# A change to a kernel

A Trainium2 kernel in raw Bass. Each change is traced through the code before it is run; then its result is given, and at the end why.

## The inputs

From the reference program:

~~~python
D_MODEL = 1024
BATCH = 1
SEQ = 256
DEPTH = 1
ML_HEADS = 4
ML_HEAD_DIM = 256
ML_W = ML_HEADS * ML_HEAD_DIM
ML_CHUNK = 64
SC_W = D_MODEL
CONV_K = 3
SB_HEADS = 16
SB_HEAD_DIM = 64
SB_W = SB_HEADS * SB_HEAD_DIM
SB_BLOCK = 128
N_BRANCH = 3
D_FF = 4 * D_MODEL
EPS = 1e-6
SPLIT_SIZES = (ML_W, ML_W, ML_W, ML_W, ML_HEADS, ML_HEADS,
               SC_W, SC_W, SC_W,
               SB_W, SB_W, SB_W,
               D_MODEL, D_MODEL, D_MODEL)
N_IN = sum(SPLIT_SIZES)
LRU_WIDTH = D_MODEL // 4
LRU_BLOCKS = 4
LRU_BLOCK_W = LRU_WIDTH // LRU_BLOCKS
LRU_CONV = 4
LRU_C = 8.0
GLA_HEADS = 4
GLA_DV = (D_MODEL // 4) // GLA_HEADS
GLA_DK = GLA_DV // 2
GLA_GATE_RANK = 16
GLA_TAU = 16.0
GLA_CHUNK = 64
MOBA_HEADS = 8
MOBA_DH = (D_MODEL // 2) // MOBA_HEADS
MOBA_BLOCK = 256
MOBA_TOPK = 3
MOBA_Q_CHUNK = 128
REL_BUCKETS = 32
REL_MAX_DIST = 128
D_FF_2 = -(-8 * D_MODEL // (3 * 256)) * 256
GLA_QK_W = GLA_HEADS * GLA_DK
GLA_V_W = GLA_HEADS * GLA_DV
RMS_EPS = 1e-6
def setup_inputs(seed=0):
    out = dict(first_inputs(seed))
    for name, value in second_inputs(seed + 1).items():
        if name != "x":
            out[name + "_2"] = value
    return out
def setup_inputs(seed=0):
    import zlib
    import numpy as np
    out = dict(_drawn_inputs(seed))
    spreads = {}
    factors = {'ml_norm_g': 4.042,
     'post_mix_norm_2': 3.472,
     'pre_ffn_norm_2': 3.398,
     'post_ffn_norm_2': 17.692,
     'lru_conv_b_2': 2.773,
     'lru_ba_2': 64.0,
     'lru_bx_2': 58.444,
     'gla_gate_b_2': 8.0,
     'gla_norm_2': 5.184,
     'rel_bias_2': 2.998}
    for name, (base, spread) in spreads.items():
        noise = np.random.default_rng([zlib.crc32(name.encode()), seed]).standard_normal(out[name].shape)
        drawn = base * np.exp(spread * noise) if base else spread * noise
        out[name] = __import__('jax').numpy.asarray(drawn.astype(out[name].dtype))
    for name, factor in factors.items():
        out[name] = (out[name] * factor).astype(out[name].dtype)
    return out
~~~

## The kernel

This version passes the check below. Parts that the changes do not touch are left out, as marked.

~~~python
from contextlib import ExitStack
import concourse.bass as bass
import concourse.mybir as mybir
F32 = mybir.dt.float32
F32R = mybir.dt.float32r
ALU = mybir.AluOpType
ACT = mybir.ActivationFunctionType
AX = mybir.AxisListType
P = 128
T = 256
TT = T // P
D = 1024
KD = D // P
NG = 512
UK = 4
EPS = 1e-6
MASKED = -1e30
ML_H, ML_D = 4, 256
# ... lines 19 to 28 left out
LRU_W, LRU_TAPS, LRU_C = 256, 4, 8.0
GLA_H, GLA_DK, GLA_DV, GLA_RANK, GLA_CHUNK, GLA_TAU = 4, 32, 64, 16, 64, 16.0
MB_H, MB_D = 8, 64
# ... lines 32 to 34 left out
C2_LRU = 0
# ... lines 36 to 42 left out
GELU_C = 2.0 * (2.0 / 3.141592653589793) ** 0.5
# ... lines 44 to 54 left out
def plan_groups():
# ... lines 56 to 73 left out
    halves("out", "w_out", 0, "xT", "tok")
    for j in range(D_FF // NG):
        g.append((f"up{j}", "w_up", [(j * NG, NG)], KD, "xT", "feat"))
# ... lines 77 to 84 stand in the diff
    g.append(("mqk1", w2, [(C2_MQ + 2 * P, 2 * P), (C2_MK + 2 * P, 2 * P)], KD, "xT", "feat"))
    halves("mix", "w_out_2", 0, "y2T", "tok")
# ... lines 87 to 90 left out
GROUPS = plan_groups()
G_AT = {grp[0]: n for n, grp in enumerate(GROUPS)}
UNITS = [(n, k, min(UK, grp[3] - k)) for n, grp in enumerate(GROUPS) for k in range(0, grp[3], UK)]
# ... lines 94 to 110 left out
def reads_before(n, eng):
    return sum(eng in readers(GROUPS[m][0]) for m in range(n + 1))
# ... lines 113 to 115 left out
TURN_AT = {}
_b = 0
for _name, _k, _ in TURNS:
    TURN_AT[_name] = _b
# ... lines 120 to 122 left out
U_IF = 1
# ... lines 124 to 130 stand in the diff
        return (stack or ctx).enter_context(nc.sbuf_tensor(name, shape, dt))
# ... lines 132 to 139 left out
    tok = sb("tok", [P, TT, D])
# ... lines 141 to 204 left out
    two = ExitStack()
    y2T_hi = sb("y2T_hi", [P, KD, T], F32R, stack=two)
    y2T_lo = sb("y2T_lo", [P, KD, T], F32R, stack=two)
    gain_b = sb("gain_b", [P, D], stack=two)
# ... lines 209 to 212 left out
    mixed = sb("mixed", [P, TT, D], stack=area)
    area.close()
    LC = LRU_W // P
# ... lines 216 to 223 stand in the diff
    mb_inv = sb("mb_inv", [P, MB_H, TT], stack=two)
    GD = GLA_H * GLA_DV
    gv = sb("gv", [P, TT, GD + GLA_RANK], stack=two)
    gqk = sb("gqk", [P, 2, T], stack=two)
# ... lines 228 to 231 left out
    gla = sb("gla", [P, 6, T], stack=two)
# ... lines 233 to 240 left out
    lruT = sb("lruT", [P, 2 * LC, T + LRU_TAPS - 1], stack=two)
# ... lines 242 to 245 left out
    M = [ctx.enter_context(nc.psum_tensor(f"m{i}", [P, NG], F32)) for i in range(4)]
    landed = [sem(f"landed{i}") for i in range(LANDS)]
    x_in, rows_in, con_in, small_in, gain_in, late_in = (
        sem(n) for n in ("x_in", "rows_in", "con_in", "small_in", "gain_in", "late_in"))
    tab_out, copies_out, bias_in, stored = (sem(n) for n in ("tab_out", "copies_out", "bias_in", "stored"))
    hi_ready, lo_ready, units_done = sem("hi_ready"), sem("lo_ready"), sem("units_done")
    read_act, read_dve = sem("read_act"), sem("read_dve")
    turned, turn_hi, turn_lo = sem("turned"), sem("turn_hi"), sem("turn_lo")
    sq_act, sq_dve, rstd_ready = sem("sq_act"), sem("sq_dve"), sem("rstd_ready")
    norm_act, norm_dve = sem("norm_act"), sem("norm_dve")
    act_step, dve_step, pool_step = sem("act_step"), sem("dve_step"), sem("pool_step")
# ... lines 257 to 271 left out
    mb_s, mb_logit, mb_max_ready, mb_e, mb_pt, mb_p, mb_av, mb_y = (
        sem(n) for n in ("mb_s", "mb_logit", "mb_max_ready", "mb_e", "mb_pt", "mb_p", "mb_av", "mb_y"))
    g_sets, glr_turned, glr_ready, g_gate, g_ln, g_min, g_cum, g_exp, g_qk, g_at, g_atc, g_atm = (
        sem(n) for n in ("g_sets", "glr_turned", "glr_ready", "g_gate", "g_ln", "g_min", "g_cum", "g_exp",
                         "g_qk", "g_at", "g_atc", "g_atm"))
    kl_turned, kl_ready, g_kv, g_state, g_o, g_osq, g_oss, g_rs, g_y, g_sig = (
        sem(n) for n in ("kl_turned", "kl_ready", "g_kv", "g_state", "g_o", "g_osq", "g_oss", "g_rs", "g_y",
                         "g_sig"))
    l_conv, l_gates, l_sig, l_exp, l_m2, l_mult, l_y, l_hi, l_lo, l_gin, l_gel, l_lam, l_sp, l_spn = (
# ... lines 281 to 290 left out
    def _(sp):
# ... lines 292 to 296 left out
        def load(u):
            n, k, m = UNITS[u]
            _, weight, segs, *_ = GROUPS[n]
            if u >= LANDS:
                sp.wait_ge(lo_ready, u - LANDS + 1)
            at = 0
# ... lines 303 to 308 left out
        for u in range(NU):
            load(u)
            if u == 0:
                sp.dma_start(w_if[:], dram["w_in"][:, C_IF:C_IF + 2 * ML_H].rearrange(
                    "(k p) n -> p k n", p=P)).then_inc(small_in, 16)
                sp.dma_start(b_if[:], dram["b_if"].to_broadcast([P, 2 * ML_H])).then_inc(small_in, 16)
                sp.dma_start(hot[:], dram["hot"]).then_inc(small_in, 16)
                sp.dma_start(sel[:], dram["sel"]).then_inc(small_in, 16)
                sp.dma_start(rel33[0:BUCKETS, :], dram["rel_bias_2"]).then_inc(small_in, 16)
            if u == 2:
                sp.wait_ge(tab_ready, 1)
                sp.dma_start(by_distance.rearrange("a (h j) -> (a h) j", h=MB_H), tab[:]).then_inc(tab_out, 16)
            if u == SB0:
                sp.wait_ge(tab_out, 16)
                sp.dma_start(by_query, by_distance.to_broadcast([P, MB_H * 2 * T])).then_inc(copies_out, 16)
            if u == FIRST_U["up1"]:
                sp.wait_ge(turn_lo, TURN_AT["merged"] + 4)
                sp.wait_ge(turn_hi, TURN_AT["merged"] + 4)
                sp.dma_start(gain_a[:], dram["norm_final_g"].to_broadcast([P, D])).then_inc(gain_in, 16)
            if u == B2 + 1:
                sp.wait_ge(x_done, 1)
                sp.dma_start(gw2[:], dram["gla_gate_w2_2"]).then_inc(late_in, 16)
                for i, name in enumerate(("lru_wa_2", "lru_wx_2")):
# ... lines 332 to 338 stand in the diff
                sp.dma_start(bias[:, :, 0:P], bass.AP(by_query.tensor, T - 1, [[row, P], [2 * T, MB_H], [1, P]])
                             ).then_inc(bias_in, 16)
                sp.dma_start(bias[:, :, P:3 * P],
                             bass.AP(by_query.tensor, T - 1 - P, [[row, P], [2 * T, MB_H], [1, T]])
# ... lines 343 to 354 stand in the diff
        def lhs_of(act):
            return {"xT": (xT_hi, xT_lo), "ysbT": (ysbT_hi, ysbT_lo), "ymlT": (ymlT_hi, ymlT_lo),
                    "yscT": (yscT_hi, yscT_lo), "aT": (aT_hi, aT_lo), "y2T": (y2T_hi, y2T_lo),
                    "a2T": (a2T_hi, a2T_lo)}[act]
        def turned_ready(stage, tiles):
            pe.wait_ge(turn_hi, TURN_AT[stage] + (tiles + 1) // 2)
            pe.wait_ge(turn_lo, TURN_AT[stage] + (tiles + 1) // 2)
        def wait_operand(name, act, k1):
# ... lines 363 to 379 left out
            elif k1 <= 2 * LC:
                pe.wait_ge(l_hi, 1)
                pe.wait_ge(l_lo, 1)
# ... lines 383 to 389 stand in the diff
            w, s = width(n), u % PARTS
            if k0 == 0 and n >= 2:
                for eng, seen in (("act", read_act), ("dve", read_dve)):
                    if eng in readers(GROUPS[n - 2][0]):
                        pe.wait_ge(seen, reads_before(n - 2, eng))
            pe.wait_ge(hi_ready, u + 1)
# ... lines 396 to 403 stand in the diff
                    for t in range(TT):
                        to = acc[:, n % 2, t, 0:w]
                        ts = slice(t * P, (t + 1) * P)
                        mm(to, xh[:, k0 + k, ts], whi[:, s, k, 0:w], start=first, stop=False)
                        mm(to, xh[:, k0 + k, ts], wlo[:, s, k, 0:w], start=False, stop=False)
                        last = mm(to, xl[:, k0 + k, ts], whi[:, s, k, 0:w], start=False, stop=end)
                else:
                    for c in range(w // P):
                        to = acc[:, n % 2, c // 2, (c % 2) * T:(c % 2 + 1) * T]
                        cs = slice(c * P, (c + 1) * P)
                        mm(to, whi[:, s, k, cs], xh[:, k0 + k, :], start=first and c % 2 == 0, stop=False,
                           skip_group_check=True)
                        mm(to, whi[:, s, k, cs], xl[:, k0 + k, :], start=False, stop=False,
                           skip_group_check=True)
                        last = mm(to, wlo[:, s, k, cs], xh[:, k0 + k, :], start=False, stop=end,
                                  skip_group_check=True)
            last.then_inc(units_done, 1)
        def turn(stage, src, col0=0, bank=0):
            _, kk, _ = [s for s in TURNS if s[0] == stage][0]
            if TURN_AT[stage]:
                pe.wait_ge(turn_hi, TURN_AT[stage])
                pe.wait_ge(turn_lo, TURN_AT[stage])
            for b in range(kk // 2):
                for i in range(2):
                    for t in range(TT):
                        k = 2 * b + i
                        last = nc.tensor.transpose(M[bank + b][:, (i * TT + t) * P:(i * TT + t + 1) * P],
                                                   src[:, t, col0 + k * P:col0 + (k + 1) * P], ident)
                last.then_inc(turned, 1)
# ... lines 433 to 483 left out
        def if_cols():
            pe.wait_ge(scans_ready, 1)
            for i, row in enumerate((i_row, bm_row)):
                for t in range(TT):
                    at = (i * TT + t) * ML_H
# ... lines 489 to 491 left out
        def ml_scores(h):
            s, b = M[2 * (h % 2)], M[2 * (h % 2) + 1]
            if h < 2:
                pe.wait_ge(sb_a, SB_H)
                pe.wait_ge(sb_y, SB_H)
                pe.wait_ge(read_dve, reads_before(G_AT["mlv1"], "dve"))
# ... lines 498 to 505 left out
        def ml_values(h):
# ... lines 507 to 514 left out
            mm(b[:, T + 1:T + 2], w[:, P:T], ones, start=True, stop=False)
# ... lines 516 to 526 stand in the diff
            mm(s[:, 0:P], q[:, 0:P], k[:, 0:P], start=True, stop=True)
            mm(s[:, P:3 * P], q[:, P:T], k, start=True, stop=True).then_inc(mb_s, 1)
        def mb_turn(h):
            pe.wait_ge(mb_e, h + 1)
# ... lines 531 to 542 stand in the diff
            mm(o[:, MB_D:2 * MB_D], p[:, T:3 * P], mbv[:, 1, v], start=False, stop=True).then_inc(mb_av, 1)
        def gla_rank():
            pe.wait_ge(read_dve, reads_before(G_AT["gv"], "dve"))
            pe.wait_ge(turn_hi, TURN_AT["gla"])
            pe.wait_ge(turn_lo, TURN_AT["gla"])
            for t in range(TT):
                last = nc.tensor.transpose(M[0][0:GLA_RANK, t * P:(t + 1) * P], gv[:, t, GD:GD + GLA_RANK], ident)
            last.then_inc(glr_turned, 1)
        def gla_gate():
            pe.wait_ge(late_in, LATE)
            pe.wait_ge(glr_ready, 1)
# ... lines 554 to 559 stand in the diff
                    hs = slice(h * GLA_DK, (h + 1) * GLA_DK)
                    last = mm(M[h][:, ts], kd[hs, ts], qd[hs, ts], start=True, stop=True)
            last.then_inc(g_at, 1)
        def gla_keys():
            pe.wait_ge(g_atc, 1)
            for t in range(TT):
                last = nc.tensor.transpose(M[3][:, t * P:(t + 1) * P], kl[:, t * P:(t + 1) * P], ident)
# ... lines 567 to 573 stand in the diff
                          start=True, stop=True)
            last.then_inc(g_kv, 1)
        def gla_values():
# ... lines 577 to 588 left out
                              skip_group_check=True)
# ... lines 590 to 596 stand in the diff
                        bs = slice(64 * b, 64 * b + 64)
                        last = mm(M[2 * i + b][bs, c * T:(c + 1) * T], wab[bs, i, c, :], lw[bs, 0, c, :],
                                  start=True, stop=True)
            last.then_inc(l_gates, 1)
# ... lines 601 to 605 left out
        mm(M[1][0:MB_H, :], rel33[:, :], hot[:, :], start=True, stop=True).then_inc(tab_done, 1)
        pe.wait_ge(vecs_ready, 1)
# ... lines 608 to 622 stand in the diff
            if name == "out0" and first_k:
                pe.wait_ge(read_dve, reads_before(G_AT["psc1"], "dve"))
                turn("merged", tok)
            if name == "up0" and first_k:
                norm_turn("h2", 2)
            if name == "gv" and first_k:
# ... lines 629 to 635 stand in the diff
                if_rows()
# ... lines 637 to 650 left out
            if u == TURN_SB:
                pe.wait_ge(sb_y, SB_H)
                pe.wait_ge(ml_y, ML_H)
                turn("ysb", tok)
            if u == TURN_ML:
# ... lines 656 to 688 stand in the diff
        activate = nc.scalar.activation
        def link(ins):
            steps[0] += 1
            ins.then_inc(act_step, 1)
            act.wait_ge(act_step, steps[0])
        def split(u):
# ... lines 695 to 701 left out
            activate(whi[:, u % PARTS, 0:m, 0:w], land[:, u % LANDS, 0:m, 0:w], ACT.Copy).then_inc(hi_ready, 1)
        def square(j, src):
            activate(tok[:, 0, :], src[:, 0, :], ACT.Square, accum_out=squares[:, j, 0:1]).then_inc(sq_act, 1)
        def scale(j, src, count):
            act.wait_ge(rstd_ready, j + 1)
            activate(tok[:, 0, :], src[:, 0, :], ACT.Copy, scale=rstd[:, j, 0:1]).then_inc(norm_act, 1)
        def turn_split(stage, hi, k_to=0, bank=0):
            _, kk, gain = [s for s in TURNS if s[0] == stage][0]
            for b in range(kk // 2):
                act.wait_ge(turned, TURN_AT[stage] + b + 1)
                if gain is None:
                    last = activate(hi[:, k_to + 2 * b:k_to + 2 * b + 2, :],
                                    M[bank + b][:, :].rearrange("p (k t) -> p k t", k=2), ACT.Copy)
# ... lines 715 to 721 stand in the diff
            act.wait_ge(units_done, LAST_U[name] + 1)
# ... lines 723 to 741 left out
        def ml_squares(h):
# ... lines 743 to 746 left out
            last.then_inc(ml_ss, 1)
# ... lines 748 to 754 stand in the diff
        def mb_weights(h):
            act.wait_ge(mb_pt, h + 1)
            if h >= 2:
                act.wait_ge(mb_av, h - 1)
            activate(mbp[:, h % 2], M[2][:, 0:3 * P], ACT.Copy).then_inc(mb_p, 1)
        def gla_logs():
# ... lines 761 to 764 left out
            activate(gla[:, 0], gla[:, 0], ACT.Ln, bias=1.0).then_inc(g_ln, 1)
        def gla_exps():
            act.wait_ge(g_cum, 1)
            activate(gla[:, 3], gla[:, 1], ACT.Exp).then_inc(g_exp, 1)
            activate(gla[:, 4], gla[:, 1], ACT.Exp, scale=-1.0).then_inc(g_exp, 1)
            activate(gla[:, 5], gla[:, 2], ACT.Exp).then_inc(g_exp, 1)
# ... lines 771 to 780 left out
        def lru_log():
            lam = vecs[:, V_AT["lru_lambda_2"]:V_AT["lru_lambda_2"] + LC]
            link(activate(lamb[:, 0], lam, ACT.Abs))
            activate(lamb[:, 1], lamb[:, 0], ACT.Exp, scale=-1.0).then_inc(l_lam, 1)
        def lru_sigmoids():
            act.wait_ge(l_gates, 1)
            for i, (at, name) in enumerate(((1, "lru_ba_2"), (2, "lru_bx_2"))):
                for c in range(LC):
                    for b in range(2):
                        bs = slice(64 * b, 64 * b + 64)
                        last = activate(lw[bs, at, c, :], M[2 * i + b][bs, c * T:(c + 1) * T], ACT.Sigmoid,
# ... lines 792 to 798 stand in the diff
            for c in range(LC):
                activate(lw[:, 3, c, :], lw[:, 1, c, :], ACT.Exp, scale=lamb[:, 6, c:c + 1])
            for c in range(LC):
                last = activate(lw[:, 4, c, :], lw[:, 1, c, :], ACT.Tanh, scale=lamb[:, 7, c:c + 1])
            last.then_inc(l_exp, 1)
        def lru_root():
            act.wait_ge(l_m2, 1)
            activate(lw[:, 4], lw[:, 6], ACT.Sqrt).then_inc(l_mult, 1)
# ... lines 807 to 817 stand in the diff
        activate(w_if_hi[:], w_if[:], ACT.Copy).then_inc(if_hi, 1)
        scale(0, x_tok, 1)
        act.wait_ge(tab_done, 1)
        activate(tab[:, :], M[1][0:MB_H, :], ACT.Copy).then_inc(tab_ready, 1)
        split(0)
        act.wait_ge(vecs_ready, 1)
        turn_split("x", xT_hi)
        split(1)
        for u in range(NU):
# ... lines 827 to 832 stand in the diff
                link(activate(e_row[:, :], f_row[:, :], ACT.Abs))
                link(activate(e_row[:, :], e_row[:, :], ACT.Exp, scale=-1.0))
                activate(e_row[:, :], e_row[:, :], ACT.Ln, bias=1.0).then_inc(e_ready, 1)
            if u == U_IF + 6:
                act.wait_ge(cols_turned, 1)
                act.wait_ge(c_ready, 1)
                activate(floor_col[:].rearrange("p t h -> p (t h)"), M[2][:, TT * ML_H:2 * TT * ML_H], ACT.Exp,
                         scale=-1.0).then_inc(floor_ready, 1)
# ... lines 841 to 850 left out
            if ends and name[:3] == "mlo":
                j = int(name[3])
                product_done(name)
                activate(mlo[:, :, j * NG:(j + 1) * NG], acc[:, n % 2], ACT.Exp, scale=-1.0).then_inc(read_act, 1)
            if ends and name[:3] in ("gsb", "gml", "gsc"):
                product_done(name)
                if name != "gsb0":
                    act.wait_ge(read_dve, reads_before(n - 1, "dve"))
                activate(gate[:], acc[:, n % 2], ACT.Sigmoid).then_inc(read_act, 1)
# ... lines 860 to 863 left out
            if ends and name[:3] == "scb":
                j = int(name[3])
                act.wait_ge(read_dve, reads_before(n, "dve"))
                activate(yscT_hi[:, 4 * j:4 * j + 4, :], conv[:], ACT.Copy).then_inc(ysc_hi, 1)
            if ends and name == "psc1":
                turn_split("merged", xT_hi)
            if ends and name == "out1":
                act.wait_ge(read_dve, reads_before(n, "dve"))
# ... lines 872 to 882 left out
            if ends and name == "down1":
                act.wait_ge(read_dve, reads_before(n, "dve"))
                square(2, x_tok)
                act.wait_ge(x_done, 1)
# ... lines 887 to 919 stand in the diff
                act.wait_ge(x_done, 2)
                square(5, x_tok)
                scale(5, x_tok, 4)
                turn_split("h4", xT_hi)
            if ends and name[:2] == "gu":
                j = int(name[2:])
                product_done(name)
                activate(sig2[:, j % 2, :], acc[:, n % 2, 0, :], ACT.Sigmoid).then_inc(sig2_ready, 1)
                act.wait_ge(read_dve, reads_before(n, "dve"))
                activate(a2T_hi[:, 2 * j:2 * j + 2, :].rearrange("p a b -> p (a b)"), act2[:, j % 2, :],
                         ACT.Copy).then_inc(act2_hi, 1)
            if ends and name == "dn1":
                act.wait_ge(read_dve, reads_before(n, "dve"))
                square(6, mixed)
    @block.vector
    def _(dve):
        v = nc.vector
        steps = [0]
        def link(ins):
            steps[0] += 1
            ins.then_inc(dve_step, 1)
            dve.wait_ge(dve_step, steps[0])
# ... lines 942 to 953 left out
        def scale(j, src):
            dve.wait_ge(rstd_ready, j + 1)
            v.tensor_scalar(tok[:, 1, :], src[:, 1, :], rstd[:, j, 1:2], None, ALU.mult).then_inc(norm_dve, 1)
        def turn_split(stage, hi, lo, k_to=0, bank=0):
            _, kk, gain = [s for s in TURNS if s[0] == stage][0]
            for b in range(kk // 2):
                dve.wait_ge(turn_hi, TURN_AT[stage] + b + 1)
                ks = slice(k_to + 2 * b, k_to + 2 * b + 2)
                if gain is None:
                    last = v.tensor_tensor(lo[:, ks, :], M[bank + b][:, :].rearrange("p (k t) -> p k t", k=2),
                                           hi[:, ks, :].bitcast(F32), ALU.subtract)
# ... lines 965 to 971 stand in the diff
        def product_done(name):
            dve.wait_ge(units_done, LAST_U[name] + 1)
        def sb_softplus(h):
            dve.wait_ge(sb_log, h + 1)
            w = sbw[:, h % 2]
            v.scalar_tensor_tensor(out=w, in0=M[h % 2][:, 0:3 * P], scalar=0.0, in1=w, op0=ALU.max,
                                   op1=ALU.add).then_inc(sb_t, 1)
# ... lines 979 to 1001 left out
        def conv_taps(j):
            for tap in reversed(range(CONV_K)):
                for i in range(4):
# ... lines 1005 to 1009 left out
                    else:
                        last = v.scalar_tensor_tensor(out=conv[:, i, :], in0=z, scalar=w, in1=conv[:, i, :],
                                                      op0=ALU.mult, op1=ALU.add)
                link(last)
        def mb_logits(h):
# ... lines 1015 to 1023 stand in the diff
            v.tensor_scalar(mb_max[:, h, :], mb_max[:, h, :], -1.0, None, ALU.mult).then_inc(mb_max_ready, 1)
        def mb_result(h):
            dve.wait_ge(mb_av, h + 1)
# ... lines 1027 to 1033 stand in the diff
            v.tensor_copy(glrT[:, :], M[0][0:GLA_RANK, 0:T]).then_inc(glr_ready, 1)
        def gla_cumulative():
            b = vecs[:, V_AT["gla_gate_b_2"]:V_AT["gla_gate_b_2"] + 1]
            dve.wait_ge(g_ln, 1)
            link(v.tensor_scalar(gla[:, 1], M[1][:, 0:T], b, 0.0, ALU.add, ALU.min))
            link(v.tensor_tensor(gla[:, 1], gla[:, 1], gla[:, 0], ALU.subtract))
            link(v.tensor_scalar(gla[:, 2], gla[:, 1], 1.0 / GLA_TAU, None, ALU.mult))
            dve.wait_ge(g_sets, 1)
            link(v.tensor_tensor_scan(gla[:, 1], gnew, gla[:, 2], 0.0, ALU.mult, ALU.add))
            cum = gla[:, 1].rearrange("p (n c) -> p n c", c=GLA_CHUNK)
            last = cum[:, :, GLA_CHUNK - 1:GLA_CHUNK].to_broadcast([P, T // GLA_CHUNK, GLA_CHUNK])
            v.tensor_tensor(gla[:, 2].rearrange("p (n c) -> p n c", c=GLA_CHUNK), last, cum,
# ... lines 1046 to 1051 stand in the diff
            v.tensor_tensor(kl, gqk[:, 1, :], gla[:, 5], ALU.mult).then_inc(g_qk, 1)
        def gla_keys():
            dve.wait_ge(kl_turned, 1)
            v.tensor_copy(kl_tok[:].rearrange("p t c -> p (t c)"), M[3][:, 0:T]).then_inc(kl_ready, 1)
# ... lines 1056 to 1068 left out
        def gla_result():
# ... lines 1070 to 1072 left out
            v.tensor_reduce(gss[:, 0, :], gsq, AX.X, ALU.add).then_inc(g_oss, 1)
# ... lines 1074 to 1078 left out
        def lru_decay():
            dve.wait_ge(l_lam, 1)
            e, w, w2, s = lamb[:, 1], lamb[:, 2], lamb[:, 3], lamb[:, 4]
# ... lines 1082 to 1095 left out
        def lru_conv():
            dve.wait_ge(g_sets, 1)
            dve.wait_ge(read_dve, reads_before(G_AT["lru"], "dve"))
            for tap in reversed(range(LRU_TAPS)):
                for c in range(LC):
                    r = V_AT["lru_conv_w_2"] + tap * LC + c
                    w, x = vecs[:, r:r + 1], lruT[:, c, tap:tap + T]
                    if tap == LRU_TAPS - 1:
                        last = v.tensor_scalar(lw[:, 0, c, :], x, w, None, ALU.mult)
                    else:
                        last = v.scalar_tensor_tensor(out=lw[:, 0, c, :], in0=x, scalar=w, in1=lw[:, 0, c, :],
                                                      op0=ALU.mult, op1=ALU.add)
                link(last)
            for c in range(LC):
                r = V_AT["lru_conv_b_2"] + c
# ... lines 1111 to 1119 stand in the diff
            link(v.tensor_scalar(q, p, 1.0, None, ALU.add))
            link(v.reciprocal(q, q))
            link(v.scalar_tensor_tensor(out=m2, in0=p, scalar=2.0, in1=q, op0=ALU.mult, op1=ALU.mult))
# ... lines 1123 to 1145 stand in the diff
                link(v.scalar_tensor_tensor(out=mixed[:, t, :], in0=mixed[:, t, :], scalar=rstd[:, j, t:t + 1],
                                            in1=gain[:, :], op0=ALU.mult, op1=ALU.mult))
# ... lines 1148 to 1162 left out
        for u in range(NU):
            n = UNITS[u][0]
# ... lines 1165 to 1170 stand in the diff
                v.tensor_tensor(if_tok[:], M[3][:, 0:TT * 2 * ML_H].rearrange("p (t c) -> p t c", t=TT),
                                b_if[:].unsqueeze(1).to_broadcast([P, TT, 2 * ML_H]), ALU.add).then_inc(if_ready, 1)
# ... lines 1173 to 1198 left out
            if ends and name[:3] in ("sbq", "sbk", "mlq", "mlk"):
# ... lines 1200 to 1203 left out
                v.tensor_scalar(to[:, 4 * j:4 * j + 4, :].rearrange("p a b -> p (a b)"), flat, by, None,
                                ALU.mult).then_inc(read_dve, 1)
# ... lines 1206 to 1250 left out
            if ends and name[:3] in ("psb", "pml", "psc"):
# ... lines 1252 to 1257 left out
                else:
                    link(v.tensor_tensor(gated[:], acc[:, n % 2], gate[:], ALU.mult))
                    v.tensor_tensor(m, m, gated[:], ALU.add).then_inc(read_dve, 1)
            if ends and name == "psc1":
                turn_split("merged", xT_hi, xT_lo)
            if ends and name[:3] == "out" or ends and name[:4] == "down":
# ... lines 1264 to 1266 left out
                v.tensor_tensor(x, acc[:, n % 2], x, ALU.add).then_inc(read_dve, 1)
            if ends and name == "out1":
                dve.wait_ge(read_dve, reads_before(n, "dve"))
# ... lines 1270 to 1272 left out
            if ends and name[:2] == "up":
                j = int(name[2:])
                dve.wait_ge(relu_ready, j + 1)
                v.scalar_tensor_tensor(out=relu2[:, j % 2, :], in0=flat, scalar=0.0, in1=relu[:, j % 2, :],
                                       op0=ALU.max, op1=ALU.mult).then_inc(read_dve, 1)
                dve.wait_ge(read_dve, reads_before(n, "dve"))
# ... lines 1279 to 1282 left out
            if ends and name == "down1":
                dve.wait_ge(read_dve, reads_before(n, "dve"))
                square(2, x_tok)
                dve.wait_ge(rstd_ready, 3)
                dve.wait_ge(gain_in, 16)
# ... lines 1288 to 1291 left out
                dve.wait_ge(x_done, 1)
# ... lines 1293 to 1321 stand in the diff
                    qk = mbqk[:, int(name[3])].rearrange("p c t -> p (c t)")
                    v.tensor_scalar(qk[:, 0:NG], acc[:, n % 2, 0, :], MB_D ** -0.5, None, ALU.mult)
# ... lines 1324 to 1326 left out
                elif name == "lru":
                    last = v.tensor_copy(lruT[:, :, LRU_TAPS - 1:], flat.rearrange("p (a b) -> p a b", b=T))
                else:
# ... lines 1330 to 1343 stand in the diff
                v.tensor_copy(mixed[:, :, j * NG:(j + 1) * NG], acc[:, n % 2]).then_inc(read_dve, 1)
# ... lines 1345 to 1351 stand in the diff
                scale(5, x_tok)
                turn_split("h4", xT_hi, xT_lo)
            if ends and name[:2] == "gu":
# ... lines 1355 to 1357 left out
                v.tensor_tensor(act2[:, j % 2, :], acc[:, n % 2, 1, :], sig2[:, j % 2, :],
                                ALU.mult).then_inc(read_dve, 1)
# ... lines 1360 to 1362 left out
                                ALU.subtract).then_inc(act2_lo, 1)
# ... lines 1364 to 1370 stand in the diff
        g = nc.gpsimd
        steps = [0]
        def link(ins):
            steps[0] += 1
            ins.then_inc(pool_step, 1)
            pool.wait_ge(pool_step, steps[0])
# ... lines 1377 to 1416 left out
        link(g.affine_select(out=gattn[:], in_=gattn[:], pattern=[[0, GLA_H], [0, TT], [1, P]],
                             compare_op=ALU.is_ge, fill=0.0, base=0, channel_multiplier=-1))
# ... lines 1419 to 1450 left out
def kernel(**inputs):
# ... lines 1452 to 1467 left out
    dram = {name: nc.dram_tensor("in_" + name, a.shape, F32, kind="ExternalInput").ap() for name, a in arrays.items()}
# ... lines 1469 to 1472 left out
~~~

## The check

Each version is built for the chip and then run in the instruction-level simulator with its race detector on. The run must end, and the outputs must be finite and agree with the reference within bounds. A version can fail by a data race, a semaphore race, a deadlock, NaN or inf, wrong values, a read of memory that it has not written, or a refusal by the build. The simulator fills memory that was never written with NaN and refuses most reads of bytes that still belong to an earlier tile.

## Change 1, to the kernel above

~~~diff
--- before.py
+++ after.py
@@ -77,8 +77,8 @@
     halves("down", "w_down", 0, "aT", "tok", KF)
     w2 = "w_in_2"
     g.append(("gv", w2, [(C2_GV, GLA_H * GLA_DV + GLA_RANK)], KD, "xT", "tok"))
+    g.append(("lru", w2, [(C2_LRU, 2 * LRU_W)], KD, "xT", "feat"))
     g.append(("gqk", w2, [(C2_GQ, 2 * P)], KD, "xT", "feat"))
-    g.append(("lru", w2, [(C2_LRU, 2 * LRU_W)], KD, "xT", "feat"))
     g.append(("gout", w2, [(C2_GOUT, GLA_H * GLA_DV)], KD, "xT", "tok"))
     g.append(("mqk0", w2, [(C2_MQ, 2 * P), (C2_MK, 2 * P)], KD, "xT", "feat"))
     g.append(("mv", w2, [(C2_MV, NG)], KD, "xT", "tok"))
@@ -124,7 +124,9 @@
 TURN_SB = ML0 + 6
 TURN_ML = TURN_SB + 2
 B2 = FIRST_U["gv"]
-MB0 = B2 + 12
+MB_AT = [(B2 + 11, 4), (B2 + 12, 2), (B2 + 12, 4), (B2 + 13, 2), (B2 + 14, 1), (B2 + 14, 3), (B2 + 15, 1),
+         (B2 + 15, 2), (B2 + 15, 4), (B2 + 16, 2), (B2 + 17, 1)]
+MB_TURN0, MB_TURN1 = (B2 + 15, 3), (B2 + 17, 2)
 def build(nc, dram, out):
     ctx = ExitStack()
     def sb(name, shape, dt=F32, stack=None):
@@ -216,8 +218,8 @@
     mbqk = sb("mbqk", [P, 2, 4, T], stack=two)
     mbv = sb("mbv", [P, TT, MB_H * MB_D], stack=two)
     bias = sb("bias", [P, MB_H, 3 * P], stack=two)
-    lw = sb("lw", [P, 10, LC, T], stack=two)
-    mbs = sb("mbs", [P, 2, 3 * P], stack=two)
+    lw = sb("lw", [P, 9, LC, T], stack=two)
+    mbs = sb("mbs", [P, 3, 3 * P], stack=two)
     mbp = sb("mbp", [P, 2, 3 * P], stack=two)
     mb_max = sb("mb_max", [P, MB_H, TT], stack=two)
     mb_sum = sb("mb_sum", [P, MB_H, TT], stack=two)
@@ -332,7 +334,8 @@
                     for c in range(LC):
                         sp.dma_start(wab[:, i, c, :], dram[name][2 * c:2 * c + 2].rearrange("b i j -> (b i) j")
                                      ).then_inc(late_in, 16)
-                sp.dma_start(gain_b[:], dram["post_mix_norm_2"].to_broadcast([P, D])).then_inc(late_in, 16)
+            if u == B2 + 5:
+                sp.dma_start(gain_b[:], dram["post_mix_norm_2"].to_broadcast([P, D])).then_inc(gain_in, 16)
             if u == B2 + 9:
                 sp.wait_ge(copies_out, 16)
                 row = MB_H * 2 * T - 1
@@ -343,12 +346,12 @@
                              ).then_inc(bias_in, 16)
             if u == FIRST_U["dn0"]:
                 sp.wait_ge(x_done, 2)
-                sp.dma_start(gain_b[:], dram["post_ffn_norm_2"].to_broadcast([P, D])).then_inc(late_in, 16)
+                sp.dma_start(gain_b[:], dram["post_ffn_norm_2"].to_broadcast([P, D])).then_inc(gain_in, 16)
         for t in range(TT):
             sp.wait_ge(x_done, 3 + t)
             sp.dma_start(out[t * P:(t + 1) * P, :], x_tok[:, t, :]).then_inc(stored, 16)
         sp.wait_ge(stored, 16 * TT)
-    LATE = 16 * (1 + 2 * LC + 1)
+    LATE = 16 * (1 + 2 * LC)
     @block.tensor
     def _(pe):
         mm = nc.tensor.matmul
@@ -383,7 +386,7 @@
                 turned_ready("gla", 2)
             else:
                 turned_ready("moba0" if k1 <= 6 else "moba1", 2)
-        def product(u, halfway):
+        def product(u, between):
             n, k0, m = UNITS[u]
             name, _, _, kk, act, form = GROUPS[n]
             xh, xl = lhs_of(act)
@@ -396,8 +399,8 @@
             pe.wait_ge(lo_ready, u + 1)
             for k in range(m):
                 first, end = k0 + k == 0, k0 + k == kk - 1
-                if k == m // 2:
-                    halfway(u)
+                if k > 0:
+                    between(u, k)
                 if k % 2 == 0:
                     wait_operand(name, act, k0 + k + 2)
                 if form == "tok":
@@ -516,11 +519,8 @@
             mm(b[:, T + 1:T + 2], w[:, T:T + P], ones, start=False, stop=True).then_inc(ml_num, 1)
         def mb_scores(h):
             pe.wait_ge(read_dve, reads_before(G_AT[f"mqk{h // 4}"], "dve"))
-            if h == 0:
-                pe.wait_ge(turn_hi, TURN_AT["gla"] + 1)
-                pe.wait_ge(turn_lo, TURN_AT["gla"] + 1)
             if h >= 2:
-                pe.wait_ge(mb_y, h - 1)
+                pe.wait_ge(mb_max_ready, h - 1)
             half, c, o = h // 4, h % 4 // 2, MB_D * (h % 2)
             q, k = mbqk[o:o + MB_D, half, c, :], mbqk[o:o + MB_D, half, 2 + c, :]
             s = M[h % 2]
@@ -531,12 +531,18 @@
             if h >= 1:
                 pe.wait_ge(mb_p, h)
             for i in range(3):
-                last = nc.tensor.transpose(M[2][:, i * P:(i + 1) * P], mbs[:, h % 2, i * P:(i + 1) * P],
+                last = nc.tensor.transpose(M[2][:, i * P:(i + 1) * P], mbs[:, h % 3, i * P:(i + 1) * P],
                                            ident)
             last.then_inc(mb_pt, 1)
         def mb_values(h):
             pe.wait_ge(mb_p, h + 1)
-            o, p = M[h % 2], mbp[:, h % 2]
+            if h == 0:
+                pe.wait_ge(read_dve, reads_before(G_AT["mv"], "dve"))
+                pe.wait_ge(turn_hi, TURN_AT["gla"] + 1)
+                pe.wait_ge(turn_lo, TURN_AT["gla"] + 1)
+            else:
+                pe.wait_ge(mb_y, h)
+            o, p = M[3], mbp[:, h % 2]
             v = slice(h * MB_D, (h + 1) * MB_D)
             mm(o[:, 0:MB_D], p[:, 0:P], mbv[:, 0, v], start=True, stop=True)
             mm(o[:, MB_D:2 * MB_D], p[:, P:T], mbv[:, 0, v], start=True, stop=False)
@@ -554,6 +560,7 @@
             mm(M[1][:, 0:T], gw2[:, :], glrT[:, :], start=True, stop=True).then_inc(g_gate, 1)
         def gla_scores():
             pe.wait_ge(g_qk, 3)
+            pe.wait_ge(l_sig, 1)
             for t in range(TT):
                 ts = slice(t * P, (t + 1) * P)
                 for h in range(GLA_H):
@@ -567,7 +574,6 @@
             last.then_inc(kl_turned, 1)
         def gla_additions():
             pe.wait_ge(kl_ready, 1)
-            pe.wait_ge(l_sig, 1)
             for n in range(3):
                 o, t = GLA_CHUNK * (n % 2), n // 2
                 last = mm(M[n][:, 0:GD], kl_tok[o:o + GLA_CHUNK, t, :], gv[o:o + GLA_CHUNK, t, 0:GD],
@@ -590,7 +596,7 @@
             last.then_inc(g_o, 1)
         def lru_gates():
             pe.wait_ge(l_conv, 1)
-            pe.wait_ge(kl_ready, 1)
+            pe.wait_ge(g_cum, 1)
             for i in range(2):
                 for c in range(LC):
                     for b in range(2):
@@ -608,15 +614,26 @@
         pe.wait_ge(tab_ready, 1)
         norm_turn("x", 1)
         def moba_step(i):
+            if 3 <= i < MB_H + 3:
+                mb_values(i - 3)
             if 2 <= i < MB_H + 2:
-                mb_values(i - 2)
-            if 1 <= i <= MB_H:
-                mb_turn(i - 1)
+                mb_turn(i - 2)
             if 0 <= i < MB_H:
                 mb_scores(i)
-        def halfway(u):
-            if MB0 <= u < MB0 + MB_H // 2:
-                moba_step(2 * (u - MB0))
+        def between(u, k):
+            if (u, k) == (B2 + 2, 2):
+                gla_rank()
+            if (u, k) == (B2 + 8, 2):
+                gla_keys()
+            if (u, k) in MB_AT:
+                moba_step(MB_AT.index((u, k)))
+            if (u, k) == MB_TURN0:
+                pe.wait_ge(mb_y, 4)
+                pe.wait_ge(mb_max_ready, 7)
+                turn("moba0", tok, 2 * P, 0)
+            if (u, k) == MB_TURN1:
+                pe.wait_ge(mb_y, MB_H)
+                turn("moba1", tok, 4 * P, 1)
         for u in range(NU):
             name = GROUPS[UNITS[u][0]][0]
             first_k = UNITS[u][1] == 0
@@ -629,7 +646,7 @@
                 norm_turn("h3", 3)
             if name == "gu0" and first_k:
                 norm_turn("h4", 4)
-            product(u, halfway)
+            product(u, between)
             if u == U_IF:
                 if_gates()
             if u == U_IF + 2:
@@ -656,33 +673,19 @@
                 pe.wait_ge(yml_ready, 1)
                 turn("yml", mlo)
             if u == B2 + 2:
-                gla_rank()
-            if u == B2 + 3:
                 gla_gate()
             if u == B2 + 5:
+                lru_gates()
+            if u == B2 + 7:
                 gla_scores()
-            if u == B2 + 6:
-                gla_keys()
-            if u == B2 + 7:
-                lru_gates()
             if u == B2 + 8:
                 gla_additions()
             if u == B2 + 9:
                 gla_values()
             if u == B2 + 11:
                 pe.wait_ge(g_y, 1)
-                turn("gla", tok)
-            if MB0 <= u < MB0 + MB_H // 2:
-                moba_step(2 * (u - MB0) + 1)
-            if u == MB0 + 3:
-                pe.wait_ge(mb_y, 4)
-                turn("moba0", tok, 2 * P, 3)
-            if u == MB0 + 4:
-                moba_step(MB_H)
-            if u == MB0 + 5:
-                moba_step(MB_H + 1)
-                pe.wait_ge(mb_y, MB_H)
-                turn("moba1", tok, 4 * P, 3)
+                turn("gla", tok, 0, 3)
+            between(u, UNITS[u][2])
     @block.scalar
     def _(act):
         steps = [0]
@@ -715,7 +718,7 @@
                 else:
                     for i in range(2):
                         g = V_AT[gain] + 2 * b + i
-                        last = activate(hi[:, k_to + 2 * b + i, :], M[b][:, i * T:(i + 1) * T], ACT.Copy,
+                        last = activate(hi[:, k_to + 2 * b + i, :], M[bank + b][:, i * T:(i + 1) * T], ACT.Copy,
                                         scale=vecs[:, g:g + 1])
                 last.then_inc(turn_hi, 1)
         def product_done(name):
@@ -748,7 +751,7 @@
             act.wait_ge(ml_ss, h + 1)
         def mb_exps(h):
             act.wait_ge(mb_max_ready, h + 1)
-            s = mbs[:, h % 2]
+            s = mbs[:, h % 3]
             activate(s[:, 0:P], s[:, 0:P], ACT.Exp, bias=mb_max[:, h, 0:1], accum_out=mb_sum[:, h, 0:1])
             activate(s[:, P:3 * P], s[:, P:3 * P], ACT.Exp, bias=mb_max[:, h, 1:2],
                      accum_out=mb_sum[:, h, 1:2]).then_inc(mb_e, 1)
@@ -792,7 +795,7 @@
                                         bias=vecs[bs, V_AT[name] + c:V_AT[name] + c + 1])
             last.then_inc(l_sig, 1)
             act.wait_ge(l_gin, 1)
-            activate(lw[:, 9], lw[:, 8], ACT.Sigmoid, scale=GELU_C).then_inc(l_gel, 1)
+            activate(lw[:, 8], lw[:, 6], ACT.Sigmoid, scale=GELU_C).then_inc(l_gel, 1)
         def lru_decays():
             act.wait_ge(l_spn, 1)
             act.wait_ge(l_sig, 1)
@@ -807,11 +810,14 @@
         def lru_result():
             act.wait_ge(l_y, 1)
             activate(y2T_hi[:, 0:LC, :], lw[:, 7], ACT.Copy).then_inc(l_hi, 1)
-        def moba_step(i):
-            if 1 <= i <= MB_H:
-                mb_weights(i - 1)
-            if 0 <= i < MB_H:
-                mb_exps(i)
+        def moba_steps(of):
+            for at in of:
+                if at in MB_AT:
+                    i = MB_AT.index(at)
+                    if 2 <= i < MB_H + 2:
+                        mb_weights(i - 2)
+                    if 0 <= i < MB_H:
+                        mb_exps(i)
         act.wait_ge(x_in, 32)
         square(0, x_tok)
         act.wait_ge(small_in, 80)
@@ -827,6 +833,11 @@
             n = UNITS[u][0]
             name = GROUPS[n][0]
             ends = u == LAST_U[name]
+            if u == B2 + 12:
+                turn_split("gla", y2T_hi, LC, 3)
+            moba_steps([(u - 1, UNITS[u - 1][2])])
+            if u == MB_TURN1[0] + 1:
+                turn_split("moba1", y2T_hi, LC + 4, 1)
             split(u + 2)
             if u == U_IF + 2:
                 act.wait_ge(rows_ready, 1)
@@ -887,33 +898,28 @@
                 square(3, x_tok)
                 scale(3, x_tok, 3)
                 turn_split("h3", xT_hi)
+            if u == B2 + 1:
                 lru_log()
-            if u == B2 + 4:
+            if u == B2 + 3:
                 gla_logs()
                 gla_exps()
             if u == B2 + 6:
+                lru_sigmoids()
+            if u == B2 + 7:
+                lru_decays()
+            if u == B2 + 8:
                 gla_copies()
-            if u == B2 + 8:
-                lru_sigmoids()
                 act.wait_ge(read_dve, reads_before(G_AT["gout"], "dve"))
                 activate(gsig[:], gout[:], ACT.Sigmoid).then_inc(g_sig, 1)
             if u == B2 + 9:
-                lru_decays()
+                lru_root()
             if u == B2 + 10:
                 gla_squares()
-            if u == B2 + 11:
-                lru_root()
-            if u == MB0:
+            if u == B2 + 12:
                 lru_result()
-                turn_split("gla", y2T_hi, LC)
-            if MB0 <= u < MB0 + MB_H // 2:
-                moba_step(2 * (u - MB0))
-                moba_step(2 * (u - MB0) + 1)
-            if u == MB0 + 4:
-                turn_split("moba0", y2T_hi, LC + 2, 3)
-                moba_step(MB_H)
-            if u == MB0 + 5:
-                turn_split("moba1", y2T_hi, LC + 4, 3)
+            moba_steps([(u, k) for k in range(1, UNITS[u][2])])
+            if u == MB_TURN0[0]:
+                turn_split("moba0", y2T_hi, LC + 2, 0)
             if ends and name == "mix1":
                 act.wait_ge(read_dve, reads_before(n, "dve"))
                 square(4, mixed)
@@ -965,7 +971,7 @@
                 else:
                     for i in range(2):
                         g, k = V_AT[gain] + 2 * b + i, k_to + 2 * b + i
-                        last = v.scalar_tensor_tensor(out=lo[:, k, :], in0=M[b][:, i * T:(i + 1) * T],
+                        last = v.scalar_tensor_tensor(out=lo[:, k, :], in0=M[bank + b][:, i * T:(i + 1) * T],
                                                       scalar=vecs[:, g:g + 1], in1=hi[:, k, :].bitcast(F32),
                                                       op0=ALU.mult, op1=ALU.subtract)
                 last.then_inc(turn_lo, 1)
@@ -1015,9 +1021,9 @@
             dve.wait_ge(mb_s, h + 1)
             if h == 0:
                 dve.wait_ge(bias_in, 32)
-            if h >= 2:
-                dve.wait_ge(mb_pt, h - 1)
-            s = mbs[:, h % 2]
+            if h >= 3:
+                dve.wait_ge(mb_pt, h - 2)
+            s = mbs[:, h % 3]
             link(v.tensor_tensor(s, M[h % 2][:, 0:3 * P], bias[:, h, :], ALU.add))
             v.tensor_reduce(mb_max[:, h, 0:1], s[:, 0:P], AX.X, ALU.max)
             link(v.tensor_reduce(mb_max[:, h, 1:2], s[:, P:3 * P], AX.X, ALU.max))
@@ -1027,7 +1033,7 @@
             link(v.reciprocal(mb_inv[:, h, :], mb_sum[:, h, :]))
             for t in range(TT):
                 last = v.tensor_scalar(tok[:, t, 2 * P + h * MB_D:2 * P + (h + 1) * MB_D],
-                                       M[h % 2][:, t * MB_D:(t + 1) * MB_D], mb_inv[:, h, t:t + 1], None, ALU.mult)
+                                       M[3][:, t * MB_D:(t + 1) * MB_D], mb_inv[:, h, t:t + 1], None, ALU.mult)
             last.then_inc(mb_y, 1)
         def gla_rank():
             dve.wait_ge(glr_turned, 1)
@@ -1046,6 +1052,7 @@
                             ALU.subtract).then_inc(g_cum, 1)
         def gla_scaled():
             dve.wait_ge(g_exp, 4)
+            dve.wait_ge(read_dve, reads_before(G_AT["gqk"], "dve"))
             v.scalar_tensor_tensor(out=qd, in0=gqk[:, 0, :], scalar=float(GLA_DK) ** -0.5, in1=gla[:, 3],
                                    op0=ALU.mult, op1=ALU.mult).then_inc(g_qk, 1)
             v.tensor_tensor(kd, gqk[:, 1, :], gla[:, 4], ALU.mult).then_inc(g_qk, 1)
@@ -1111,9 +1118,9 @@
                 last = v.tensor_scalar(lw[:, 0, c, :], lw[:, 0, c, :], vecs[:, r:r + 1], None, ALU.add)
             last.then_inc(l_conv, 1)
             g = lruT[:, LC:2 * LC, LRU_TAPS - 1:]
-            link(v.tensor_tensor(lw[:, 8], g, g, ALU.mult))
-            link(v.tensor_scalar(lw[:, 8], lw[:, 8], 0.044715, 1.0, ALU.mult, ALU.add))
-            v.tensor_tensor(lw[:, 8], lw[:, 8], g, ALU.mult).then_inc(l_gin, 1)
+            link(v.tensor_tensor(lw[:, 6], g, g, ALU.mult))
+            link(v.tensor_scalar(lw[:, 6], lw[:, 6], 0.044715, 1.0, ALU.mult, ALU.add))
+            v.tensor_tensor(lw[:, 6], lw[:, 6], g, ALU.mult).then_inc(l_gin, 1)
         def lru_scan():
             dve.wait_ge(l_exp, 1)
             p, q, m2 = lw[:, 4], lw[:, 5], lw[:, 6]
@@ -1123,23 +1130,26 @@
             v.tensor_scalar(m2, m2, ROOT_FLOOR, None, ALU.max).then_inc(l_m2, 1)
         def lru_result():
             link(v.tensor_tensor(lw[:, 7], lw[:, 2], lw[:, 0], ALU.mult))
-            link(v.tensor_tensor(lw[:, 9], lw[:, 9], lruT[:, LC:2 * LC, LRU_TAPS - 1:], ALU.mult))
+            link(v.tensor_tensor(lw[:, 8], lw[:, 8], lruT[:, LC:2 * LC, LRU_TAPS - 1:], ALU.mult))
             dve.wait_ge(l_mult, 1)
             link(v.memset(lw[:, 4, :, 0:1], 1.0))
             link(v.tensor_tensor(lw[:, 5], lw[:, 7], lw[:, 4], ALU.mult))
             for c in range(LC):
                 last = v.tensor_tensor_scan(lw[:, 6, c, :], lw[:, 3, c, :], lw[:, 5, c, :], 0.0, ALU.mult, ALU.add)
             link(last)
-            v.tensor_tensor(lw[:, 7], lw[:, 6], lw[:, 9], ALU.mult).then_inc(l_y, 1)
+            v.tensor_tensor(lw[:, 7], lw[:, 6], lw[:, 8], ALU.mult).then_inc(l_y, 1)
         def lru_rest():
             dve.wait_ge(l_hi, 1)
             v.tensor_tensor(y2T_lo[:, 0:LC, :], lw[:, 7], y2T_hi[:, 0:LC, :].bitcast(F32),
                             ALU.subtract).then_inc(l_lo, 1)
-        def moba_step(i):
-            if 2 <= i < MB_H + 2:
-                mb_result(i - 2)
-            if 0 <= i < MB_H:
-                mb_logits(i)
+        def moba_steps(of):
+            for at in of:
+                if at in MB_AT:
+                    i = MB_AT.index(at)
+                    if 3 <= i < MB_H + 3:
+                        mb_result(i - 3)
+                    if 0 <= i < MB_H:
+                        mb_logits(i)
         def residual(j, gain, done):
             dve.wait_ge(rstd_ready, j + 1)
             for t in range(TT):
@@ -1165,6 +1175,11 @@
             name = GROUPS[n][0]
             ends = u == LAST_U[name]
             flat = acc[:, n % 2].rearrange("p a b -> p (a b)")
+            if u == B2 + 12:
+                turn_split("gla", y2T_hi, y2T_lo, LC, 3)
+            moba_steps([(u - 1, UNITS[u - 1][2])])
+            if u == MB_TURN1[0] + 1:
+                turn_split("moba1", y2T_hi, y2T_lo, LC + 4, 1)
             split(u + 2)
             if u == U_IF:
                 dve.wait_ge(if_done, 1)
@@ -1293,29 +1308,29 @@
                 square(3, x_tok)
                 scale(3, x_tok)
                 turn_split("h3", xT_hi, xT_lo)
+            if u == B2 + 2:
+                gla_rank()
                 lru_decay()
             if u == B2 + 3:
-                gla_rank()
+                gla_cumulative()
             if u == B2 + 4:
-                gla_cumulative()
-            if u == B2 + 5:
+                lru_conv()
+            if u == B2 + 6:
                 gla_scaled()
-            if u == B2 + 6:
-                lru_conv()
-            if u == B2 + 7:
+            if u == B2 + 8:
                 gla_keys()
+                lru_scan()
             if u == B2 + 9:
                 gla_states()
             if u == B2 + 10:
-                lru_scan()
                 gla_result()
             if u == B2 + 11:
                 lru_result()
-            if u == MB0:
+            if u == B2 + 12:
                 lru_rest()
-                turn_split("gla", y2T_hi, y2T_lo, LC)
-            if MB0 <= u < MB0 + MB_H // 2:
-                moba_step(2 * (u - MB0))
+            moba_steps([(u, k) for k in range(1, UNITS[u][2])])
+            if u == MB_TURN0[0]:
+                turn_split("moba0", y2T_hi, y2T_lo, LC + 2, 0)
             if ends and name in ("mqk0", "mqk1", "gqk", "mv", "gv", "gout", "lru"):
                 product_done(name)
                 if name[:3] == "mqk":
@@ -1330,14 +1345,6 @@
                     to = {"mv": mbv, "gv": gv, "gout": gout}[name]
                     last = v.tensor_copy(to[:], acc[:, n % 2, :, 0:width(n)])
                 last.then_inc(read_dve, 1)
-            if MB0 <= u < MB0 + MB_H // 2:
-                moba_step(2 * (u - MB0) + 1)
-            if u == MB0 + 4:
-                turn_split("moba0", y2T_hi, y2T_lo, LC + 2, 3)
-                moba_step(MB_H)
-            if u == MB0 + 5:
-                moba_step(MB_H + 1)
-                turn_split("moba1", y2T_hi, y2T_lo, LC + 4, 3)
             if ends and name[:3] == "mix" or ends and name[:2] == "dn":
                 j = int(name[-1])
                 product_done(name)
@@ -1345,7 +1352,7 @@
             if ends and name == "mix1":
                 dve.wait_ge(read_dve, reads_before(n, "dve"))
                 square(4, mixed)
-                dve.wait_ge(late_in, LATE)
+                dve.wait_ge(gain_in, 32)
                 residual(4, gain_b, 1)
                 dve.wait_ge(x_done, 2)
                 square(5, x_tok)
@@ -1364,7 +1371,7 @@
             if ends and name == "dn1":
                 dve.wait_ge(read_dve, reads_before(n, "dve"))
                 square(6, mixed)
-                dve.wait_ge(late_in, LATE + 16)
+                dve.wait_ge(gain_in, 48)
                 residual(6, gain_b, 2)
     @block.gpsimd
     def _(pool):
~~~

### Trace

**Step 1. Inventory, in diff order.**
- plan_groups: `lru` moves ahead of `gqk`.
- MB_AT holds 11 (unit, k) places; MB_TURN0 and MB_TURN1 replace MB0.
- `lw` 10→9 planes, `mbs` 2→3 slots.
- SP: the `gain_b` loads move to `gain_in`; LATE drops by 16.
- PE: `between(u, k)` runs before each k>0 and after the product. Scores wait on mb_max_ready; `mbs` uses h%3; values go to M[3]; `lru_gates` waits g_cum; the l_sig wait moves to `gla_scores`. The gla turn uses bank 3, moba0 bank 0, moba1 bank 1.
- ACT and DVE: `M[bank + b]` in the gain branch; the gelu path moves from lw 8/9 to 6/8; stages move; `moba_steps` is new.
- DVE: a gqk wait is added; gain_in 32 and 48 replace the late_in waits.

**Step 2. Units.** UK=4 and KD=8 give gv B2+0,1; lru 2,3; gqk 4,5; gout 6,7; mqk0 8,9; mv 10,11; mqk1 12,13; the mix groups start at 14. If mix0 took k 4..7 at unit 15, `wait_operand` would need moba0 before its turn at (15,3). The old kernel turned moba0 after product 15 and moba1 after product 17 and passed, so left-out lines 94-110 must cut the mix units differently. Units 14 and 15 covering k 0..3 of mix0 and mix1, and 16 and 17 covering two tiles each, fit both the old code and the new places (16,2) and (17,2). Those lines are unseen; no fault follows from print.

**Step 3. Does every engine reach all 11 steps?** PE meets (11,4), (12,4), (15,4) and (16,2) at product end, through `between(u, UNITS[u][2])`. ACT and DVE meet them at the top of the next trip, through `(u - 1, UNITS[u - 1][2])`. Inner places come from `range(1, UNITS[u][2])`; with m=2 at unit 17 this yields k=1, which is step 10. Each runs once, in index order. At u=0 the key is (-1, m), absent from MB_AT.

**Step 4. Weight slots.** Can PE wait inside product u for work that DVE issues after `split(u+2)`? The old halfway step 4 at unit 14 waited mb_y 3, made by DVE in trip 14 after its split. So the split cannot need product u to finish. End places run before the next split. No cycle here.

**Step 5. GLA and LRU order.** `gla_rank` at (2,2) waits reads_before(gv), from DVE trip 1, and the h3 turn counts. DVE trip 2 copies M[0], then runs `lru_decay`, whose l_lam comes from ACT trip 1. `gla_gate` after product 2 waits `late_in` 80: one gw2 DMA plus four wab, 16·5. ACT trip 3 gives g_ln and DVE trip 3 gives g_cum. `lru_conv` in trip 4 waits for the lruT copy of trip 3.

**Step 6. Is g_cum enough for `lru_gates`, which writes M[0..3]?** M[0]'s reader is the glrT copy, before g_gate. M[1]'s readers are gla_logs, before g_ln, and the DVE add, linked before g_cum. M[2] and M[3] were last used by h3, whose turn counts PE has waited for. Sufficient.

**Step 7.** `gla_scores` after product 7 overwrites M[0..3]; `pe.wait_ge(l_sig, 1)` orders it after the sigmoids, and g_qk 3 needs the new gqk wait, met in trip 5. `gla_keys` at (8,2) waits g_atc from ACT trip 8. DVE trip 8 makes kl_ready before `lru_scan`, so `gla_additions` can run. Its lost l_sig wait now sits earlier in PE's order.

**Step 8. lw.** Is lw 6 overwritten while the gelu sigmoid reads it? `lru_scan` writes m2=lw[:,6] after `l_exp`, which ACT raises in `lru_decays`, later than that sigmoid. ScalarE's queue is strict FIFO by the Trainium skill's PSUM page, and the increment sits on an engine instruction. The same wait covers DVE's read of lw 8. The scan output into lw 6 follows l_mult, after the Sqrt's read. Indices stop at 8 in the printed lines.

**Step 9. Moba on paper.** Step i on PE: values(i-3), turn(i-2), scores(i).
- Step 0 at (11,4): the gla turn has just used M[3]; scores(0) goes to M[0]. The earlier `pe.wait_ge(g_y, 1)` follows the GLA result chain, whose inner lines are left out.
- Step 3 at (13,2): values(0) waits mb_p 1, the mv copy, and both gla turn counts, so M[3] is free. DVE result(0) then gives mb_y 1.
- Step 4: values(1) waits mb_y 1; scores(4) waits mb_max_ready 3, so logits(2) has read M[0]. The mqk1 copy comes from DVE trip 13.
- Step 10: values(7) waits mb_y 7, given in step 9.

PE needs ACT and DVE work only from steps at or before i-1; ACT and DVE step i need PE step i. No circular wait.

**Step 10. Rings.** logits(h) writes mbs[h%3] after mb_pt h-2, meaning turns 0..h-3; for h=3 that is turn 0, slot 0's last reader. ACT's exps in slot 0 precede that turn through mb_e. mbp keeps its mb_av wait. M[2] is rewritten after mb_p h.

**Step 11. Turns.** Moba0 at (15,3) writes M[0]: mb_y 4 covers tok heads 0..3, and mb_max_ready 7 covers logits(6), the last M[0] reader. Scores(7) uses M[1]. DVE reaches result(3) and logits(6) in trip 15 step 6, before its own turn_split. Moba1 writes M[1] after mb_y 8, and result(7) stands behind logits(7) on DVE. In turn_split DVE waits turn_hi, so ACT and DVE do not meet in one bank. The bank 3 turn needs `M[bank + b]`, changed on both engines.

**Step 12. gain_in.** Counts are 16 (up1), 32 (B2+5), 48 (dn0). SP waits x_done 1 at B2+1; DVE waits gain_in 16 before it raises x_done 1. The dn0 load waits x_done 2, after DVE's wait for 32. No count can be met by another load.

**Step 13. Space.** lw loses 2048 bytes and mbs gains 1536, so later buffers shift down by 512. `mixed` overlays this region, but it is written only after mix products that need all mb, lru and gla results. Full layout lines are left out.

**Step 14. Weighing.** No fault found. The riskiest new access is the moba0 turn into M[0] inside product 15, closed by `pe.wait_ge(mb_max_ready, 7)`. Residual doubt lies in the unseen unit cutting and scratch aliases. The forecast is a pass.

Verdict before the run: it passes the check (chance of passing: 85 in 100).

### Result

The version passed the check.

## Why change 1 passed

A near version failed with a data race:

~~~text
PsumBankConflict: PSUM bank conflict (core 0): PE WRITE(m0) and the earlier DVE READ(m0) both use PSUM bank 4, partitions 0-31, and nothing orders them: the earlier instruction is DVE instruction #447 and engine PE is only synchronized with DVE instructions through #446.
Prior Instruction I-9328 : DVE TensorTensor wait:S[mb_pt]>=4 out=[dt.float32@mbs_set:[[1152, 128], [1, 384]]] in=[dt.float32@m0_set:[[512, 128], [1, 384]], dt.float32@bias_set+2304:[[3072, 128], [1, 384]]] op=AluOpType.add  update:S[dve_step]++1
[cut]
~~~

From that version to this one:

~~~diff
--- before.py
+++ after.py
@@ -127,5 +127,5 @@
 MB_AT = [(B2 + 11, 4), (B2 + 12, 2), (B2 + 12, 4), (B2 + 13, 2), (B2 + 14, 1), (B2 + 14, 3), (B2 + 15, 1),
          (B2 + 15, 2), (B2 + 15, 4), (B2 + 16, 2), (B2 + 17, 1)]
-MB_TURN0, MB_TURN1 = (B2 + 15, 2), (B2 + 17, 2)
+MB_TURN0, MB_TURN1 = (B2 + 15, 3), (B2 + 17, 2)
 def build(nc, dram, out):
     ctx = ExitStack()
@@ -630,4 +630,5 @@
             if (u, k) == MB_TURN0:
                 pe.wait_ge(mb_y, 4)
+                pe.wait_ge(mb_max_ready, 7)
                 turn("moba0", tok, 2 * P, 0)
             if (u, k) == MB_TURN1:
~~~

The weak place is the `moba0` turn, which this change moves from bank 3 after product 15 to bank 0 inside it. Its transposes write M[0], last read by `mb_logits(6)`.

PE's earlier waits stop short of that read. `scores(7)` waits for `mb_max_ready` 6, which covers logits 0 to 5. `mb_y` 4 covers `mb_result(3)`, which DVE issues just before `mb_logits(6)` in moba step 6. `pe.wait_ge(mb_max_ready, 7)` closes the gap, because that count follows the linked add and reductions of head 6.

The near version lacks this line. Its message names a DVE TensorTensor add with `S[mb_pt]>=4`, and h - 2 = 4 gives h = 6. `bias_set+2304` is 6·384, and the input is m0. PE was synchronized through #446, likely the last instruction of `mb_result(3)`; the add is #447. The PE instruction is cut from the message, but it writes m0, and in the printed code the first PE write to M[0] after `mb_scores(6)` is the `moba0` turn.

Moving the turn from (15,2) to (15,3) only puts it behind the `wait_operand` call at k=2, and no printed wait there counts `mb_logits(6)`. Without the new line the read would still be unordered (not run).

The deciding rule comes from the message: two engines on one PSUM bank and partitions need an order. The Trainium skill's PSUM page also makes such an overlap a hardware error.

The trace in hindsight. The forecast was right. Step 11 decided it: it named `mb_max_ready` 7 as covering logits(6), the last M[0] reader, and step 14 ranked that access as the riskiest. The near version's message confirms it.

Step 2 guessed how the mix units are cut, and step 3's m=2 at unit 17 rests on that. Steps 6, 9 and 13 lean in part on left-out lines: the M[1] reader in `gla_logs`, the chain behind `g_y`, and the layout. The pass settles these doubts for the simulator only.

To carry over. When a transpose or matmul is moved onto another PSUM bank, find that bank's last reader on each other engine. Check that a wait counts past that exact read, since a wait met by the instruction just before it on the same engine is one short.
